# A change to a kernel

A Trainium2 kernel in raw Bass. Each change is traced through the code before it is run; then its result is given, and at the end why.

## The inputs

From the reference program:

~~~python
D_MODEL = 1024
BATCH = 1
SEQ = 256
DEPTH = 2
N_A_LAYERS = DEPTH // 2
N_B_LAYERS = DEPTH - N_A_LAYERS
D_SSM = D_MODEL
SSM_GROUP = 16
N_GROUPS = D_SSM // SSM_GROUP
STATE = 64
N_HEADS = 16
HEAD_DIM = 64
D_ATT = N_HEADS * HEAD_DIM
D_FF = 2816
CONV_W = 3
Q_BLOCK = 128
EPS = 1e-6
DT_MIN = 1e-3
DT_MAX = 1e-1
N_HEADS_A = 16
N_KV_A = 4
HEAD_DIM_A = 64
WINDOW = 128
N_HEADS_B = 8
KEY_DIM_B = 128
VAL_DIM_B = 128
CONV_K = 4
CHUNK = 64
NUM_BUCKETS = 32
MAX_DISTANCE = 128
DN_ALPHA = (2 * DEPTH) ** 0.25
DN_BETA = (8 * DEPTH) ** -0.25
LN_EPS = 1e-5
NORM_EPS = 1e-6
NEG_INF = -1e30
Q_A = N_HEADS_A * HEAD_DIM_A
KV_W = N_KV_A * HEAD_DIM_A
QK_B = N_HEADS_B * KEY_DIM_B
V_B = N_HEADS_B * VAL_DIM_B
CONV_CH = 2 * QK_B + V_B
SPLIT_SIZES = (Q_A, KV_W, KV_W, CONV_CH, N_HEADS_B, N_HEADS_B, V_B, 2 * D_MODEL)
N_IN = sum(SPLIT_SIZES)
SPLIT_POINTS = tuple(int(s) for s in np.cumsum(SPLIT_SIZES)[:-1])
_drawn_inputs = setup_inputs
def setup_inputs(seed=0):
    out = dict(first_inputs(seed))
    for name, value in second_inputs(seed + 1).items():
        if name != "x":
            out[name + "_2"] = value
    return out
def setup_inputs(seed=0):
    import zlib
    import numpy as np
    out = dict(_drawn_inputs(seed))
    spreads = {}
    factors = {'norm_mix': 5.139,
     'norm_ffn': 2.668,
     'norm_kv': 5.112,
     'norm_final': 2.723,
     'ssm_a_re': 8.0,
     'ssm_b_re': 3.231,
     'ssm_b_im': 3.204,
     'ssm_c_re': 3.255,
     'ssm_c_im': 3.207,
     'ffn_conv_b': 7.917,
     'dn_norm_g_2': 6.942,
     'sinks_2': 8.0,
     'rel_bias_2': 3.131}
    for name, (base, spread) in spreads.items():
        noise = np.random.default_rng([zlib.crc32(name.encode()), seed]).standard_normal(out[name].shape)
        drawn = base * np.exp(spread * noise) if base else spread * noise
        out[name] = __import__('jax').numpy.asarray(drawn.astype(out[name].dtype))
    for name, factor in factors.items():
        out[name] = (out[name] * factor).astype(out[name].dtype)
    return out
~~~

## The kernel

This version passes the check below. Parts that the changes do not touch are left out, as marked.

~~~python
import math
from contextlib import ExitStack
import numpy as np
import concourse.bass as bass
from concourse import mybir
F32 = mybir.dt.float32
F32R = mybir.dt.float32r
ALU = mybir.AluOpType
ACT = mybir.ActivationFunctionType
AX_X = mybir.AxisListType.X
P = 128
SEQ = 256
D = 1024
KT = D // P
TT = SEQ // P
D_FF = 2816
FT = D_FF // P
DEPTH = 2
EPS = 1e-6
LN_EPS = 1e-5
NORM_EPS = 1e-6
ALPHA = (2 * DEPTH) ** 0.25
# ... lines 23 to 36 left out
PK, PN = 4, 512
RAW, SPL = 2, 3
TRP = 4
# ... lines 40 to 47 left out
C_ID, C_LE, C_LT, C_GT, C_ONE = (i * P for i in range(5))
# ... lines 49 to 79 left out
def plan():
    panels, gemms = [], {}
# ... lines 82 to 89 left out
        gemms[name] = cols
# ... lines 91 to 94 left out
    def ffn(f, up, down, index):
        add(f"up{f}", up, index, KT, paired(D_FF))
        add(f"down{f}", down, index, FT, straight(D))
# ... lines 98 to 106 left out
    for i in range(DEPTH):
        ffn(2 + 2 * i, "ffn_w13_2", "ffn_w2_2", (i, 0))
        add(f"win{i}", "w_in_2", (i,), KT, straight(3072, 1536) + straight(1536) + straight(3072, 4624))
        for j in range(2):
            add(f"brA{i}_{j}", "w_branch_a_2", (i,), KT, straight(PN, j * PN))
        add(f"brB{i}", "w_branch_b_2", (i,), KT, straight(D))
# ... lines 113 to 118 stand in the diff
    [("ffn_conv_w", 66, 0)],
# ... lines 120 to 123 left out
def build(nc, T, out):
    panels, gemms = plan()
    n_panels = len(panels)
    es = ExitStack()
    with es:
        def sb(name, shape, dt=F32, stack=es):
            return stack.enter_context(nc.sbuf_tensor(name, shape, dt))
        sems = {}
        def sem(name):
            if name not in sems:
                sems[name] = es.enter_context(nc.semaphore(name))
            return sems[name]
        raw = sb("raw", [P, RAW, PK, PN])
        w_hi = sb("w_hi", [P, SPL, PK, PN], F32R)
        w_lo = sb("w_lo", [P, SPL, PK, PN], F32R)
        xT_hi = sb("xT_hi", [P, KT, SEQ], F32R)
        xT_lo = sb("xT_lo", [P, KT, SEQ], F32R)
        x = sb("x", [P, TT, D])
        xn = sb("xn", [P, TT, D])
# ... lines 143 to 146 left out
        stat = sb("stat", [P, TT, 2, 6])
        mv = sb("mv", [P, TT, 2])
        nrm = sb("nrm", [P, 4, TT])
# ... lines 150 to 152 left out
        def const(at, n=P):
            return cst[:, at:at + n]
        ident = const(C_ID)
# ... lines 156 to 199 left out
        hbuf = sb("hbuf", [P, 2, 2, SEQ], F32, s2)
# ... lines 201 to 212 left out
        gates = sb("gates", [P, TT, 2, D], F32, s4)
# ... lines 214 to 226 left out
        L = sb("L", [P, TT, 8, P], F32, s4b)
# ... lines 228 to 239 left out
        trp = [es.enter_context(nc.psum_tensor(f"trp{i}", [P, 512], F32)) for i in range(TRP)]
        ftab_d = nc.dram_tensor("ftab_d", (HEADS, P, P), F32, kind="Internal").ap()
        raw_loaded = [sem(f"raw_loaded{i}") for i in range(RAW)]
        hi_ready, lo_ready, panel_used = sem("hi_ready"), sem("lo_ready"), sem("panel_used")
        acc_ready = sem("acc_ready")
        acc_freed = [sem("acc_freed0"), sem("acc_freed1")]
        use, filled = {}, {}
        n_use = n_fill = 0
        def uses(name, count, gemm=None):
# ... lines 249 to 271 left out
        for half in range(2):
# ... lines 273 to 309 left out
        tsplits = {}
# ... lines 311 to 319 left out
        norms = {n: i for i, n in enumerate(
            ["mix0", "ffn0", "kv", "ffn1", "final"] + [f"ln{j}_{i}" for i in range(DEPTH) for j in range(3)])}
# ... lines 322 to 324 left out
        shifted = {f"ln{j}_{i}": 3 * i + j for i in range(DEPTH) for j in range(3)}
        def gain_of(name):
            c0, c1 = cols[:, 0, :], cols[:, 1, :]
            if name.startswith("ln"):
                j, i = int(name[2]), int(name[4])
                at = (i * 3 + j) * 8
                return c0[:, 48 + at:48 + at + 8], c1[:, at:at + 8]
            at = {"mix0": 0, "mix1": 8, "ffn0": 16, "ffn1": 24, "kv": 32, "final": 96}[name]
            return c0[:, at:at + 8], None
# ... lines 334 to 343 left out
        def bc(ap, axis, n):
            a = ap.unsqueeze(axis)
            shape = list(a.shape)
            shape[axis] = n
            return a.to_broadcast(shape)
        class Steps:
            def __init__(self, eng, name):
                self.eng, self.sem, self.n = eng, sem(name), 0
# ... lines 352 to 354 left out
            def settle(self, but=0):
                self.eng.wait_ge(self.sem, self.n - but)
# ... lines 357 to 364 left out
        def _(sp):
# ... lines 366 to 383 left out
            for p, (w, index, k0, kt, (c0, c1)) in enumerate(panels):
                if p >= n_panels:
                    break
                src = T[w]
                for i in index:
                    src = src[i]
                src = src[k0 * P:(k0 + kt) * P, :].rearrange("(k p) n -> p k n", p=P)
# ... lines 391 to 402 left out
                slot, half = raw[:, p % RAW, 0:kt, :], PN // 2
# ... lines 404 to 413 left out
        def _(pool):
            step = Steps(pool, "pool_steps")
            tt = nc.gpsimd.tensor_tensor
            ts = nc.gpsimd.tensor_scalar
            def do(ins):
                step(ins)
                step.settle()
            for i, ((name, n, first),) in enumerate(COLUMN_TILES[2:], 2):
                pool.dma_start(stage[0:n, i, :], rows_of(name)[first:first + n, :]).then_inc(sem("conv_cols_in"), 16)
# ... lines 423 to 430 stand in the diff
                if name == "final":
                    pool.dma_start(gb[:, 0, :], T["norm_final"].partition_broadcast(P)).then_inc(sem("gain_in"), 32)
                else:
# ... lines 434 to 452 stand in the diff
                if name != "final":
# ... lines 454 to 457 left out
                if n + 1 < len(order) :
# ... lines 459 to 467 stand in the diff
                pool.wait_ge(sem("bias_in"), 16 * (i + 1))
                do(tt(biasU[:, :, :], biasL[:, :, :], bc(const(C_NEGL), 1, HEADS), ALU.add))
                tt(biasL[:, :, :], biasL[:, :, :], bc(const(C_NEGU), 1, HEADS), ALU.add).then_inc(sem("bias_ready"), 1)
                pool.wait_ge(sem("alo_ready"), 2 * (i + 1))
                for t in range(TT):
                    nc.gpsimd.tensor_copy(Ti[:, t], bc(ident, 1, DH)).then_inc(sem("Ti_init"), 1)
                for t in range(TT):
                    pool.wait_ge(sem("decay_exp"), 2 * (TT * i + t + 1))
                    tt(AT[:, t], AT[:, t], bc(const(C_LE), 1, DH), ALU.mult).then_inc(sem("decay_ready"), 1)
                    do(tt(L[:, t], L[:, t], bc(const(C_GT), 1, DH), ALU.mult))
                    tt(L[:, t], L[:, t], bc(sm[:, 0, t, :], 2, P), ALU.mult).then_inc(sem("decay_ready"), 1)
                for lv in range(LEVELS):
                    for t in range(TT):
# ... lines 481 to 487 left out
                        tt(Xm[:, t], L[:, t], bc(const(C_LVL + lv * P), 1, DH), ALU.mult).then_inc(sem("Xm_ready"), 1)
                        if lv == 0:
                            pool.wait_ge(sem("Xm_ready"), TT * LEVELS * i + t + 1)
                            pool.wait_ge(sem("Ti_init"), TT * i + t + 1)
                            tt(Ti[:, t], Ti[:, t], Xm[:, t], ALU.subtract).then_inc(sem("Ti_pairs"), 1)
# ... lines 493 to 502 stand in the diff
            step = Steps(act, "act_steps")
            A = nc.scalar.activation
            act.dma_start(ident, T["const_masks"][:, C_ID:C_ID + P]).then_inc(sem("ident_in"), 16)
            for i, parts in enumerate(COLUMN_TILES[:2]):
                at = 0
                for name, n in parts:
                    act.dma_start(stage[at:at + n, i, :], rows_of(name)[:n, :]).then_inc(sem("cols_in"), 16)
# ... lines 510 to 512 left out
            def split_hi(p):
# ... lines 514 to 516 left out
                if p >= SPL:
                    act.wait_ge(panel_used, p - SPL + 1)
                kt = panels[p][3]
                A(w_hi[:, p % SPL, 0:kt, :], raw[:, p % RAW, 0:kt, :], ACT.Copy).then_inc(hi_ready, 1)
            def gemm(name, evacuate, after=None, columns=None):
                for j, ps in enumerate(gemms[name][:columns]):
                    for p in ps[:-1]:
                        split_hi(p + SPL)
                    evacuate(j, use[name] + j)
# ... lines 526 to 534 stand in the diff
                    act.wait_ge(sem("turned"), n + 1)
                    tr = trp[n % TRP][:, :].rearrange("p (k t) -> p k t", k=2)
                    if gain is None:
                        A(xT_hi[:, 2 * g:2 * g + 2, :], tr, ACT.Copy).then_inc(sem("xhi_ready"), 2)
                        continue
                    for k in range(2):
                        kk = 2 * g + k
                        if bias is None:
                            ins = A(xT_hi[:, kk, :], tr[:, k], ACT.Copy, scale=gain[:, kk:kk + 1])
                        else:
                            ins = A(xT_hi[:, kk, :], tr[:, k], ACT.Identity, scale=gain[:, kk:kk + 1], bias=bias[:, kk:kk + 1])
                        ins.then_inc(sem("xhi_ready"), 1)
            def ffn(f):
                def gate(j, u):
                    hn = f * 11 + j
                    if hn >= 2:
                        act.wait_ge(sem("hlo_ready"), hn - 1)
                    wait_filled(act, u)
                    h = hbuf[:, hn % 2]
                    if f < 2:
                        for n in range(2):
                            c = 2 * j + n
                            ins = A(h[:, n], A4(u)[:, n], ACT.Identity, scale=cols[:, 2 + f, 2 * FT + c:2 * FT + c + 1],
                                    bias=cols[:, 1, 48 + f * FT + c:48 + f * FT + c + 1])
                            ins.then_inc(sem("tap_ready"), 1)
                        act.wait_ge(sem("conv_ready"), 2 * hn + 2)
                        A(h, h, ACT.Silu).then_inc(sem("gate_ready"), 1)
                    else:
                        A(h, A4(u)[:, 0:2], ACT.Silu).then_inc(sem("gate_ready"), 1)
                def hidden(j, u):
                    wait_evacuated(act, u)
                    A(hT_hi[:, 2 * j:2 * j + 2, :], hbuf[:, (f * 11 + j) % 2], ACT.Copy).then_inc(sem("hhi_ready"), 1)
                gemm(f"up{f}", gate, hidden)
                gemm(f"down{f}", lambda j, u: None)
# ... lines 569 to 677 left out
            for q in range(4):
# ... lines 679 to 682 left out
                    act.wait_ge(sem("ylo_ready"), q)
# ... lines 684 to 691 left out
                A(xT_hi[:, 2 * q:2 * q + 2, :], tb[:, :, :], ACT.Copy).then_inc(sem("yhi_ready"), 1)
            def glu(j, u):
                if j >= 2:
                    act.wait_ge(sem("glu_added"), j - 1)
# ... lines 696 to 705 stand in the diff
                if j < 2:
# ... lines 707 to 712 left out
            for half in range(2):
# ... lines 714 to 725 left out
                for n in range(2):
                    i = 2 * half + n
                    A(spS[:, 4 * i:4 * i + 4, :], spS[:, 4 * i:4 * i + 4, :], ACT.Ln, bias=1.0).then_inc(sem("ln_ready"), 1)
# ... lines 729 to 731 left out
            for j in range(2):
                u = use["oT"] + j
# ... lines 734 to 747 stand in the diff
                        wait_filled(act, u)
                        for n in range(4):
                            c = 4 * j + n
                            A(qkT[:, c, :], A4(u)[:, n], ACT.Copy, scale=cols[:, 4 + i, 3 * CONV_T + c:3 * CONV_T + c + 1]).then_inc(sem("tap4_ready"), 1)
                    elif j < CONV_COLS + 2:
                        wait_filled(act, u)
                        c = 4 * (j - CONV_COLS)
                        A(qaT[:, c:c + 4, :], A4(u), ACT.Copy, scale=HD ** -0.5).then_inc(*freed(u))
# ... lines 756 to 796 left out
                def beside(n):
                    j, last, p = side_panel(i, n)
# ... lines 799 to 873 left out
                gemm(f"brA{i}_1", lambda j, u: None)
                tsplit(f"delta_{i}")
# ... lines 876 to 885 stand in the diff
        def _(dve):
            step = Steps(dve, "dve_steps")
            V_ = nc.vector
            def do(ins):
                step(ins)
                step.settle()
            def split_lo(p):
# ... lines 893 to 895 left out
                kt = panels[p][3]
# ... lines 897 to 899 left out
            def gemm(name, evacuate, after=None, hold=0, columns=None):
                last = gemms[name][:columns][-1][-1]
                for j, ps in enumerate(gemms[name][:columns]):
                    for p in ps[:-1]:
                        if p <= last - hold:
                            split_lo(p + SPL)
                    evacuate(j, use[name] + j)
                    if ps[-1] <= last - hold:
                        split_lo(ps[-1] + SPL)
                    if after:
                        after(j, use[name] + j)
                late.extend(range(last - hold + 1 + SPL, last + 1 + SPL))
# ... lines 912 to 914 left out
                late.clear()
# ... lines 916 to 953 stand in the diff
                    ks = slice(2 * g, 2 * g + 2)
                    if gain is None:
                        V_.tensor_tensor(xT_lo[:, ks, :], tr, xT_hi[:, ks, :].bitcast(F32), ALU.subtract).then_inc(sem("xlo_ready"), 2)
# ... lines 957 to 969 stand in the diff
                        return V_.tensor_tensor(xs, xs, A2(u)[:, ts], ALU.add)
                    return V_.scalar_tensor_tensor(xs, xs, scale, A2(u)[:, ts], ALU.mult, ALU.add)
                def evacuate(j, u):
                    if j < len(gemms[name]) - 1:
                        wait_filled(dve, u)
                        if nat is not None:
                            dve.wait_ge(sem("xnat_ready"), naturals[nat] + 1)
                        add(u, j, slice(0, TT)).then_inc(*freed(u))
                        wait_evacuated(dve, u)
                        statistics(j)
                        return
# ... lines 981 to 992 stand in the diff
                    if f < 2:
                        for n in range(2):
                            c = 2 * j + n
                            dve.wait_ge(sem("tap_ready"), 2 * hn + 2)
                            do(V_.scalar_tensor_tensor(h[:, n, 1:], A4(u)[:, n, 0:SEQ - 1], cols[:, 2 + f, FT + c:FT + c + 1], h[:, n, 1:], ALU.mult, ALU.add))
                            V_.scalar_tensor_tensor(h[:, n, 2:], A4(u)[:, n, 0:SEQ - 2], cols[:, 2 + f, c:c + 1], h[:, n, 2:], ALU.mult, ALU.add)\
                                .then_inc(sem("conv_ready"), 1)
                    dve.wait_ge(sem("gate_ready"), hn + 1)
                    V_.tensor_tensor(h, h, A4(u)[:, 2:4], ALU.mult).then_inc(*freed(u))
                def hidden(j, u):
                    hn = f * 11 + j
                    dve.wait_ge(sem("hhi_ready"), hn + 1)
# ... lines 1005 to 1011 stand in the diff
            V_.memset(Bm[ST:P, :, :, :, 0:GH].rearrange("p r k l h -> p (r k l) h"), 0.0).then_inc(sem("Bm_cleared"), 1)
# ... lines 1013 to 1024 left out
            step(V_.reciprocal(pr(9), pr(9)))
# ... lines 1026 to 1035 stand in the diff
            def powers(to, of, n, by):
# ... lines 1037 to 1068 left out
            def input_rows(g):
                ks = slice(8 * g, 8 * g + 8)
# ... lines 1071 to 1118 left out
            for g in range(4):
                output_rows(g)
                dve.wait_ge(sem("bu_copied"), 2 * (g + 1))
                ks = slice(8 * g, 8 * g + 8)
# ... lines 1123 to 1140 left out
            for g in range(4):
                ks = slice(8 * g, 8 * g + 8)
                advance(E[:, :, ks, 1::2], E[:, :, ks, 0::2], bq[:, :, ks, 0::2], A4_, ks)
                dve.sem_inc(sem("E_ready"), 1)
            for q in range(4):
                dve.wait_ge(sem("yhi_ready"), q + 1)
                ks = slice(2 * q, 2 * q + 2)
                V_.tensor_tensor(xT_lo[:, ks, :], tb[:, :, :], xT_hi[:, ks, :].bitcast(F32), ALU.subtract).then_inc(sem("ylo_ready"), 1)
            def glu(j, u):
                dve.wait_ge(sem("glu_gate"), j + 1)
                h = hbuf[:, j % 2]
                V_.tensor_tensor(h, h, A2(u)[:, :, 0:PN // 2], ALU.mult).then_inc(*freed(u))
# ... lines 1153 to 1155 left out
                if j % 2:
# ... lines 1157 to 1167 stand in the diff
            tsplit("mix1", *gain_of("mix1"))
            def diagonal(t, hs):
                return t[:, hs, :].rearrange("p h (b q) -> p h b q", b=3)[:, :, 0::2, :]
            for i in range(4):
                half = i // 2
# ... lines 1173 to 1187 left out
            for i in range(8):
# ... lines 1189 to 1192 left out
                V_.tensor_tensor(zS[:, hs, :], zS[:, hs, :], v, ALU.subtract).then_inc(*freed(u))
                wait_evacuated(dve, u)
                V_.tensor_copy(mv[:, 0, 0:1], zS[:, 2 * i, 0:1]).then_inc(sem("logw_ready"), 1)
            for i in range(8):
                hs = slice(2 * i, 2 * i + 2)
                dve.wait_ge(sem("wexp_ready"), i + 1)
                V_.tensor_tensor(diagonal(zS, hs), diagonal(zS, hs), bc(bc(const(C_LT), 1, 2), 1, 2), ALU.mult).then_inc(sem("w_ready"), 1)
            for j in range(2):
# ... lines 1201 to 1218 stand in the diff
                    if j >= CONV_COLS:
# ... lines 1220 to 1374 left out
                    V_.tensor_tensor(L[:, t], L[:, t], sz[:, t].rearrange("p (h d) -> p h d", d=DK), ALU.mult).then_inc(sem("o_ready"), 1)
# ... lines 1376 to 1386 left out
                V_.tensor_tensor(L[:, 1], L[:, 1], A8(u + 1), ALU.add).then_inc(*freed(u + 1))
# ... lines 1388 to 1393 left out
                gemm(f"brA{i}_1", gate_a(1), hold=2)
# ... lines 1395 to 1400 stand in the diff
                    V_.tensor_tensor(g, g, A2(u), ALU.mult).then_inc(*freed(u))
                    wait_evacuated(dve, u)
                    wait_evacuated(dve, use[f"brA{i}_{j}"])
# ... lines 1404 to 1422 stand in the diff
            def claim(u):
                if u >= 2:
                    pe.wait_ge(acc_freed[u % 2], u // 2)
                return acc[u % 2]
            def product(out, pairs, first, last):
                (ah, al), (bh, bl) = pairs
# ... lines 1429 to 1442 stand in the diff
                            w = (w_hi[:, p % SPL, k, c], w_lo[:, p % SPL, k, c])
                            a = (src[0][:, k0 + k, :], src[1][:, k0 + k, :])
                            ins = product(out[:, n], (w, a), i == 0 and k == 0 and n % 2 == 0, i == len(gemms[name][j]) - 1 and k == kt - 1)
                    if n1 == 4:
                        ins.then_inc(panel_used, 1)
                    else:
                        values(name, j, u, src, p, i)
            def values(name, j, u, src, p, i):
                out = acc[u % 2][:, 512:1024].rearrange("p (t n) -> p t n", t=TT)
                _, _, k0, kt, _ = panels[p]
                for t in range(TT):
                    for k in range(kt):
                        tok = slice(t * P, t * P + P)
                        a = (src[0][:, k0 + k, tok], src[1][:, k0 + k, tok])
# ... lines 1457 to 1463 stand in the diff
                    pe.wait_ge(lo_ready, p + 1)
                    _, _, k0, kt, _ = panels[p]
# ... lines 1466 to 1471 stand in the diff
                        tok = slice(t * P, t * P + P)
                        a = (src[0][:, k0 + k, tok], src[1][:, k0 + k, tok])
                        w = (w_hi[:, p % SPL, k, :], w_lo[:, p % SPL, k, :])
                        ins = product(out[:, t], (a, w), i == 0 and k == 0, last and k == kt - 1)
                        if by_tokens and (t, k) == (0, kt - 1):
# ... lines 1477 to 1492 stand in the diff
                    for k in range(2):
                        for t in range(TT):
# ... lines 1495 to 1506 stand in the diff
            pe.wait_ge(sem("ident_in"), 16)
# ... lines 1508 to 1518 left out
            for i, parts in enumerate(COLUMN_TILES):
                n = sum(q[1] for q in parts)
# ... lines 1521 to 1527 stand in the diff
                a = claim(use["CT"] + r)
# ... lines 1529 to 1533 left out
            mm(a[0:HEADS, 0:P], relb[:, :], bsel[:, :], start=True, stop=True).then_inc(acc_ready, 1)
            def turned_inputs(f):
# ... lines 1536 to 1538 left out
                for k in range(4):
                    for r in range(2):
                        at = (2 * k + r) * P
# ... lines 1542 to 1591 left out
            for f in range(8):
# ... lines 1593 to 1595 left out
                for j in range(Q):
                    for r in range(2):
                        for k in range(4):
                            rows = slice(32 * k, 32 * k + 32)
                            ins = mm(y[rows, :, :, j], CAm[:, f % RING, j, r, k, :], E[:, r, 4 * f + k], start=False, stop=r == 1, skip_group_check=True)
# ... lines 1601 to 1621 stand in the diff
                for h in range(2):
# ... lines 1623 to 1655 left out
            turn_norm("final")
# ... lines 1657 to 1669 stand in the diff
                    for k in range(KT):
# ... lines 1671 to 1700 left out
                def beside(n):
                    j, last, p = side_panel(i, n)
                    pe.wait_ge(lo_ready, p + 1)
                    _, _, k0, kt, _ = panels[p]
# ... lines 1705 to 1807 left out
                wait_evacuated(pe, d + 4)
# ... lines 1809 to 1820 stand in the diff
                    turn_norm(f"ln2_{i}")
# ... lines 1822 to 1836 left out
~~~

## The check

Each version is built for the chip and then run in the instruction-level simulator with its race detector on. The run must end, and the outputs must be finite and agree with the reference within bounds. A version can fail by a data race, a semaphore race, a deadlock, NaN or inf, wrong values, a read of memory that it has not written, or a refusal by the build. The simulator fills memory that was never written with NaN and refuses most reads of bytes that still belong to an earlier tile.

## Change 1, to the kernel above

~~~diff
--- before.py
+++ after.py
@@ -113,6 +113,7 @@
         add(f"wo{i}", "w_out_2", (i,), KT, straight(D))
         ffn(3 + 2 * i, "ffn_w13_2", "ffn_w2_2", (i, 1))
     return panels, gemms
+XN = 3
 COLUMN_TILES = [
     [("norm_mix", 16), ("norm_ffn", 16), ("norm_kv", 8), ("ssm_d", 8), ("ln_g_2", 48), ("norm_final", 8)],
     [("ln_b_2", 48), ("ffn_conv_b", 44)],
@@ -423,8 +424,12 @@
             nc.gpsimd.memset(Bm[0:ST, :, :, :, GH:32].rearrange("p r k l h -> p (r k l) h"), 0.0).then_inc(sem("Bm_cleared"), 1)
             step(nc.gpsimd.memset(nrm[:, 1, :], -0.5))
             step.settle()
-            pool.wait_ge(sem("var_ready"), norms["mix0"] + 1)
-            tt(nrm[:, 3, :], nrm[:, 0, :], nrm[:, 1, :], ALU.pow).then_inc(sem("root_ready"), 1)
+            def inverse_root(name):
+                for t in range(TT):
+                    one = slice(t, t + 1)
+                    pool.wait_ge(sem("var_ready"), TT * norms[name] + t + 1)
+                    tt(nrm[:, 3, one], nrm[:, 0, one], nrm[:, 1, one], ALU.pow).then_inc(sem("root_ready"), 1)
+            inverse_root("mix0")
             pool.wait_ge(sem("ftab_stored"), 16)
             order = list(naturals)
             def load_gain(name):
@@ -434,19 +439,10 @@
                     j, i = int(name[2]), int(name[4])
                     pool.dma_start(gb[:, 0, :], T["ln_g_2"][i, j].partition_broadcast(P)).then_inc(sem("gain_in"), 16)
                     pool.dma_start(gb[:, 1, :], T["ln_b_2"][i, j].partition_broadcast(P)).then_inc(sem("gain_in"), 16)
-            def less_bias(name):
-                bias = gain_of(name)[1]
-                for g in range(4):
-                    n = 4 * tsplits[name] + g
-                    pool.wait_ge(sem("xhi_ready"), 2 * n + 2)
-                    if g >= 2:
-                        pool.wait_ge(sem("xlo_ready"), 2 * (n - 1))
-                    ks = slice(2 * g, 2 * g + 2)
-                    tt(hbuf[:, n % 2], xT_hi[:, ks, :].bitcast(F32), bc(bias[:, ks], 2, SEQ), ALU.subtract).then_inc(sem("less_bias"), 1)
             def natural(name):
                 n = naturals[name]
                 pool.wait_ge(sem("gain_in"), 32 * (n + 1))
-                pool.wait_ge(sem("xn_ready"), TT * (norms[name] + 1))
+                pool.wait_ge(sem("xn_ready"), XN * (norms[name] + 1))
                 for t in range(TT):
                     step(tt(x[:, t, :], xn[:, t, :], gb[:, 0, :], ALU.mult))
                 step.settle()
@@ -459,9 +455,11 @@
                     load_gain(order[n + 1])
             pool.wait_ge(sem("E_ready"), 4)
             load_gain("final")
+            for name in ("ffn0", "kv", "ffn1", "final"):
+                inverse_root(name)
             natural("final")
             for i in range(DEPTH):
-                less_bias(f"ln0_{i}")
+                inverse_root(f"ln0_{i}")
                 natural(f"ln0_{i}")
                 skew = bass.AP(ftab_d.tensor, P - 1, [[P - 1, P], [P * P, HEADS], [1, P]])
                 pool.dma_start(biasL[:, :, :], skew).then_inc(sem("bias_in"), 16)
@@ -493,10 +491,10 @@
                 pool.wait_ge(sem("z_gate"), i + 1)
                 szh = sz[:, :, :].rearrange("p t (h d) -> p (t h) d", d=DK)
                 tt(szh, szh, bc(dng[:, i, :], 1, TT * DH), ALU.mult).then_inc(sem("sz_ready"), 1)
-                less_bias(f"ln1_{i}")
+                inverse_root(f"ln1_{i}")
                 natural(f"ln1_{i}")
+                inverse_root(f"ln2_{i}")
                 if i < DEPTH - 1:
-                    less_bias(f"ln2_{i}")
                     natural(f"ln2_{i}")
         @block.scalar
         def _(act):
@@ -526,9 +524,6 @@
                     split_hi(ps[-1] + SPL)
                     if after:
                         after(j, use[name] + j)
-            def root(name):
-                act.wait_ge(sem("var_ready"), norms[name] + 1)
-                A(nrm[:, 1, :], nrm[:, 0, :], ACT.Sqrt).then_inc(sem("std_ready"), 1)
             def tsplit(name, gain=None, bias=None):
                 for g in range(4):
                     n = 4 * tsplits[name] + g
@@ -696,10 +691,8 @@
                 wait_filled(act, u)
                 A(hbuf[:, j % 2], A2(u)[:, :, PN // 2:PN], ACT.Sigmoid).then_inc(sem("glu_gate"), 1)
             gemm("glu", glu)
-            root("ffn0")
             tsplit("ffn0", *gain_of("ffn0"))
             ffn(0)
-            root("kv")
             tsplit("kv", *gain_of("kv"))
             def kv(j, u):
                 wait_filled(act, u)
@@ -734,14 +727,11 @@
                 wait_filled(act, u)
                 A(xT_hi[:, 4 * j:4 * j + 4, :], A4(u), ACT.Copy).then_inc(sem("ohi_ready"), 1)
             gemm("o", lambda j, u: None)
-            root("ffn1")
             tsplit("ffn1", *gain_of("ffn1"))
             ffn(1)
-            root("final")
             tsplit("final", *gain_of("final"))
             for i in range(DEPTH):
                 ffn(2 + 2 * i)
-                root(f"ln0_{i}")
                 tsplit(f"ln0_{i}", *gain_of(f"ln0_{i}"))
                 def win(j, u):
                     if j < CONV_COLS:
@@ -876,10 +866,8 @@
                 gemm(f"brB{i}", lambda j, u: None)
                 tsplit(f"mixed_{i}")
                 gemm(f"wo{i}", lambda j, u: None)
-                root(f"ln1_{i}")
                 tsplit(f"ln1_{i}", *gain_of(f"ln1_{i}"))
                 ffn(3 + 2 * i)
-                root(f"ln2_{i}")
                 if i < DEPTH - 1:
                     tsplit(f"ln2_{i}", *gain_of(f"ln2_{i}"))
         @block.vector
@@ -916,38 +904,34 @@
             def statistics(c, t0=0, t1=TT):
                 for t in range(t0, t1):
                     step(V_.bn_stats(stat[:, t, c, :], x[:, t, c * PN:c * PN + PN]))
-            def moments(eps, center):
+            def moments(t, eps, center):
+                one = slice(t, t + 1)
                 step.settle()
+                do(V_.bn_aggr(mv[:, t, :], stat[:, t].rearrange("p c s -> p (c s)")))
+                if center:
+                    V_.tensor_scalar(nrm[:, 0, one], mv[:, t, 1:2], eps, None, ALU.add).then_inc(sem("var_ready"), 1)
+                else:
+                    do(V_.tensor_tensor(nrm[:, 2, one], mv[:, t, 0:1], mv[:, t, 0:1], ALU.mult))
+                    V_.scalar_tensor_tensor(nrm[:, 0, one], nrm[:, 2, one], eps, mv[:, t, 1:2], ALU.add, ALU.add).then_inc(sem("var_ready"), 1)
+            def norm(name, center=False):
                 for t in range(TT):
-                    step(V_.bn_aggr(mv[:, t, :], stat[:, t].rearrange("p c s -> p (c s)")))
-                step.settle()
-                if center:
-                    V_.tensor_scalar(nrm[:, 0, :], mv[:, :, 1], eps, None, ALU.add).then_inc(sem("var_ready"), 1)
-                else:
-                    do(V_.tensor_tensor(nrm[:, 2, :], mv[:, :, 0], mv[:, :, 0], ALU.mult))
-                    V_.scalar_tensor_tensor(nrm[:, 0, :], nrm[:, 2, :], eps, mv[:, :, 1], ALU.add, ALU.add).then_inc(sem("var_ready"), 1)
-            def inverse_root(name):
-                dve.wait_ge(sem("std_ready"), norms[name])
-                do(V_.reciprocal(nrm[:, 3, :], nrm[:, 1, :]))
-            def norm(name, eps, center=False):
-                moments(eps, center)
-                inverse_root(name)
-                for t in range(TT):
-                    if center:
-                        ins = V_.tensor_scalar(xn[:, t, :], x[:, t, :], mv[:, t, 0:1], nrm[:, 3, t:t + 1], ALU.subtract, ALU.mult)
-                    else:
-                        ins = V_.tensor_scalar(xn[:, t, :], x[:, t, :], nrm[:, 3, t:t + 1], None, ALU.mult)
-                    ins.then_inc(sem("xn_ready"), 1)
-            def norm_out(name, eps):
-                moments(eps, True)
+                    dve.wait_ge(sem("root_ready"), TT * norms[name] + t + 1)
+                    for c in (slice(0, D),) if t == 0 else (slice(0, PN), slice(PN, D)):
+                        if center:
+                            ins = V_.tensor_scalar(xn[:, t, c], x[:, t, c], mv[:, t, 0:1], nrm[:, 3, t:t + 1], ALU.subtract, ALU.mult)
+                        else:
+                            ins = V_.tensor_scalar(xn[:, t, c], x[:, t, c], nrm[:, 3, t:t + 1], None, ALU.mult)
+                        ins.then_inc(sem("xn_ready"), 1)
+            def norm_out(name):
                 dve.wait_ge(sem("gain_in"), 32 * (naturals[name] + 1))
                 for t in range(TT):
                     step(V_.scalar_tensor_tensor(xn[:, t, :], x[:, t, :], mv[:, t, 0:1], gb[:, 0, :], ALU.subtract, ALU.mult))
-                inverse_root(name)
+                step.settle()
                 for t in range(TT):
+                    dve.wait_ge(sem("root_ready"), TT * norms[name] + t + 1)
                     V_.scalar_tensor_tensor(x[:, t, :], xn[:, t, :], nrm[:, 3, t:t + 1], gb[:, 1, :], ALU.mult, ALU.add).then_inc(sem("out_ready"), 1)
-            def tsplit(name, gain=None, bias=None):
-                for g in range(4):
+            def tsplit(name, gain=None, bias=None, groups=range(4)):
+                for g in groups:
                     n = 4 * tsplits[name] + g
                     dve.wait_ge(sem("xhi_ready"), 2 * n + 2)
                     tr = trp[n % TRP][:, :].rearrange("p (k t) -> p k t", k=2)
@@ -957,13 +941,17 @@
                         continue
                     leading = xT_hi[:, ks, :].bitcast(F32)
                     if bias is not None:
-                        dve.wait_ge(sem("less_bias"), 4 * shifted[name] + g + 1)
+                        for k in range(2):
+                            kk = 2 * g + k
+                            step(V_.tensor_scalar(hbuf[:, n % 2, k], leading[:, k], bias[:, kk:kk + 1], None, ALU.subtract))
                         leading = hbuf[:, n % 2]
                     for k in range(2):
                         kk = 2 * g + k
+                        if bias is not None:
+                            step.settle(1 - k)
                         V_.scalar_tensor_tensor(xT_lo[:, kk, :], tr[:, k], gain[:, kk:kk + 1], leading[:, k],
                                                 ALU.mult, ALU.subtract).then_inc(sem("xlo_ready"), 1)
-            def add_to_x(name, scale=None, nat=None):
+            def add_to_x(name, eps, center=False, scale=None, nat=None):
                 def add(u, j, ts):
                     xs = x[:, ts, j * PN:j * PN + PN]
                     if scale is None:
@@ -981,12 +969,14 @@
                     dve.wait_ge(sem("first_tokens"), residuals[name] + 1)
                     do(add(u, j, slice(0, 1)))
                     statistics(j, 0, 1)
+                    moments(0, eps, center)
                     wait_filled(dve, u)
                     add(u, j, slice(1, TT)).then_inc(*freed(u))
                     wait_evacuated(dve, u)
                     statistics(j, 1)
+                    moments(1, eps, center)
                 return evacuate
-            def ffn(f, scale=None, nat=None):
+            def ffn(f, eps, center=False, scale=None, nat=None):
                 def gate(j, u):
                     hn = f * 11 + j
                     h = hbuf[:, hn % 2]
@@ -1005,7 +995,7 @@
                     ts_ = slice(2 * j, 2 * j + 2)
                     V_.tensor_tensor(hT_lo[:, ts_, :], hbuf[:, hn % 2], hT_hi[:, ts_, :].bitcast(F32), ALU.subtract).then_inc(sem("hlo_ready"), 1)
                 gemm(f"up{f}", gate, hidden)
-                gemm(f"down{f}", add_to_x(f"down{f}", scale, nat), hold=2)
+                gemm(f"down{f}", add_to_x(f"down{f}", eps, center, scale, nat), hold=2)
             tt, ts, stt = V_.tensor_tensor, V_.tensor_scalar, V_.scalar_tensor_tensor
             def pr(i):
                 return par[:, i, :]
@@ -1026,10 +1016,9 @@
             dve.wait_ge(sem("x_in"), 16)
             statistics(0)
             statistics(1)
-            moments(EPS, False)
-            dve.wait_ge(sem("root_ready"), 1)
             for t in range(TT):
-                ts(xn[:, t, :], x[:, t, :], nrm[:, 3, t:t + 1], None, ALU.mult).then_inc(sem("xn_ready"), 1)
+                moments(t, EPS, False)
+            norm("mix0")
             def negated(q0, q1):
                 w = W[:, q0:q1]
                 do(ts(w[:, :, 1:4:2, :], bc(w[:, :, 2, :], 2, 2), -1.0, None, ALU.mult))
@@ -1157,11 +1146,13 @@
                     dve.wait_ge(sem("glu_added"), j + 1)
                     statistics(j // 2)
             gemm("glu", glu, hold=2)
-            norm("ffn0", EPS)
+            for t in range(TT):
+                moments(t, EPS, False)
+            norm("ffn0")
             tsplit("ffn0", *gain_of("ffn0"))
             late_splits()
-            ffn(0)
-            norm("kv", EPS)
+            ffn(0, EPS)
+            norm("kv")
             tsplit("kv", *gain_of("kv"))
             late_splits()
             gemm("kv", lambda j, u: None)
@@ -1201,18 +1192,18 @@
                 u = use["oT"] + j
                 dve.wait_ge(sem("ohi_ready"), j + 1)
                 V_.tensor_tensor(xT_lo[:, 4 * j:4 * j + 4, :], A4(u), xT_hi[:, 4 * j:4 * j + 4, :].bitcast(F32), ALU.subtract).then_inc(*freed(u))
-            gemm("o", add_to_x("o"), hold=2)
-            norm("ffn1", EPS)
+            gemm("o", add_to_x("o", EPS), hold=2)
+            norm("ffn1")
             tsplit("ffn1", *gain_of("ffn1"))
             late_splits()
-            ffn(1)
-            norm("final", EPS)
+            ffn(1, EPS)
+            norm("final")
             tsplit("final", *gain_of("final"))
             late_splits()
             for i in range(DEPTH):
                 last = "final" if i == 0 else f"ln2_{i - 1}"
-                ffn(2 + 2 * i, 2 * ALPHA, last)
-                norm(f"ln0_{i}", 4 * LN_EPS, True)
+                ffn(2 + 2 * i, 4 * LN_EPS, True, 2 * ALPHA, last)
+                norm(f"ln0_{i}", True)
                 tsplit(f"ln0_{i}", *gain_of(f"ln0_{i}"))
                 late_splits()
                 def short_conv(j, u):
@@ -1395,6 +1386,8 @@
                 tsplit(f"delta_{i}")
                 late_splits()
                 def gate_b(j, u):
+                    if j:
+                        tsplit(f"mixed_{i}", groups=range(2))
                     wait_filled(dve, u)
                     dve.wait_ge(sem("gate_b_ready"), i + 1)
                     g = gates[:, :, 1, j * PN:(j + 1) * PN]
@@ -1404,19 +1397,19 @@
                     ga = gates[:, :, 0, j * PN:(j + 1) * PN]
                     V_.tensor_tensor(ga, ga, g, ALU.add).then_inc(sem("mix_ready"), 1)
                 gemm(f"brB{i}", gate_b, hold=2)
-                tsplit(f"mixed_{i}")
+                tsplit(f"mixed_{i}", groups=range(2, 4))
                 late_splits()
-                gemm(f"wo{i}", add_to_x(f"wo{i}", ALPHA, f"ln0_{i}"), hold=2)
-                norm(f"ln1_{i}", LN_EPS, True)
+                gemm(f"wo{i}", add_to_x(f"wo{i}", LN_EPS, True, ALPHA, f"ln0_{i}"), hold=2)
+                norm(f"ln1_{i}", True)
                 tsplit(f"ln1_{i}", *gain_of(f"ln1_{i}"))
                 late_splits()
-                ffn(3 + 2 * i, 2 * ALPHA, f"ln1_{i}")
+                ffn(3 + 2 * i, 4 * LN_EPS, True, 2 * ALPHA, f"ln1_{i}")
                 if i < DEPTH - 1:
-                    norm(f"ln2_{i}", 4 * LN_EPS, True)
+                    norm(f"ln2_{i}", True)
                     tsplit(f"ln2_{i}", *gain_of(f"ln2_{i}"))
                     late_splits()
                 else:
-                    norm_out(f"ln2_{i}", 4 * LN_EPS)
+                    norm_out(f"ln2_{i}")
         @block.tensor
         def _(pe):
             mm = nc.tensor.matmul
@@ -1429,14 +1422,28 @@
                 mm(out, ah, bh, start=first, stop=False, skip_group_check=True)
                 mm(out, ah, bl, start=False, stop=False, skip_group_check=True)
                 return mm(out, al, bh, start=False, stop=last, skip_group_check=True)
-            def features(name, j, u, src, n0=0, n1=4, ready=None):
+            def features(name, j, u, src, n0=0, n1=4, arriving=None):
                 out = A4(u)
                 claim(u)
                 for i, p in enumerate(gemms[name][j]):
                     pe.wait_ge(lo_ready, p + 1)
                     _, _, k0, kt, _ = panels[p]
-                    if ready and j == 0:
-                        ready(k0, kt)
+                    if arriving and j == 0:
+                        for k in range(kt):
+                            arriving.leading(k0 + k)
+                            for w in (w_hi, w_lo):
+                                for n in range(4):
+                                    mm(out[:, n], w[:, p % SPL, k, n * P:n * P + P], src[0][:, k0 + k, :], start=i == k == 0 and w is w_hi and n % 2 == 0,
+                                       stop=False, skip_group_check=True)
+                            if k % 2 == 0:
+                                continue
+                            for kk in (k - 1, k):
+                                arriving.rest(k0 + kk)
+                                for n in range(4):
+                                    ins = mm(out[:, n], w_hi[:, p % SPL, kk, n * P:n * P + P], src[1][:, k0 + kk, :], start=False,
+                                             stop=i == len(gemms[name][j]) - 1 and kk == kt - 1, skip_group_check=True)
+                        ins.then_inc(panel_used, 1)
+                        continue
                     for n in range(n0, n1):
                         for k in range(kt):
                             c = slice(n * P, n * P + P)
@@ -1457,7 +1464,7 @@
                         w = (w_hi[:, p % SPL, k, 256:512], w_lo[:, p % SPL, k, 256:512])
                         ins = product(out[:, t], (a, w), i == 0 and k == 0 and t == 0, i == len(gemms[name][j]) - 1 and k == kt - 1)
                 ins.then_inc(panel_used, 1)
-            def tokens(name, j, u, src, ready=None):
+            def tokens(name, j, u, src, ready=None, arriving=None):
                 out = A2(u)
                 claim(u)
                 for i, p in enumerate(gemms[name][j]):
@@ -1466,6 +1473,24 @@
                     if ready and j == 0:
                         ready(k0, kt)
                     last = i == len(gemms[name][j]) - 1
+                    if arriving and j == 0:
+                        for k in range(kt):
+                            arriving.leading(k0 + k)
+                            for w in (w_hi, w_lo):
+                                for t in range(TT):
+                                    mm(out[:, t], src[0][:, k0 + k, t * P:t * P + P], w[:, p % SPL, k, :], start=i == k == 0 and w is w_hi,
+                                       stop=False, skip_group_check=True)
+                            if k % 2 == 0:
+                                continue
+                            for kk in (k - 1, k):
+                                arriving.rest(k0 + kk)
+                                for t in range(TT):
+                                    ins = mm(out[:, t], src[1][:, k0 + kk, t * P:t * P + P], w_hi[:, p % SPL, kk, :], start=False,
+                                             stop=last and kk == kt - 1, skip_group_check=True)
+                        ins.then_inc(panel_used, 1)
+                        if arriving.between and i == 0:
+                            arriving.between()
+                        continue
                     by_tokens = last and name in residuals and j == len(gemms[name]) - 1
                     order = [(t, k) for t in range(TT) for k in range(kt)] if by_tokens else [(t, k) for k in range(kt) for t in range(TT)]
                     for t, k in order:
@@ -1477,16 +1502,24 @@
                             ins.then_inc(sem("first_tokens"), 1)
                     ins.then_inc(panel_used, 1)
             xT, hT = (xT_hi, xT_lo), (hT_hi, hT_lo)
-            def xT_ready(name):
-                return lambda k0, kt: pe.wait_ge(sem("xlo_ready"), 8 * tsplits[name] + k0 + kt)
+            class Arriving:
+                def __init__(self, name, between=None):
+                    self.at, self.between = 8 * tsplits[name], between
+                def leading(self, k):
+                    pe.wait_ge(sem("xhi_ready"), self.at + k + 1)
+                def rest(self, k):
+                    pe.wait_ge(sem("xlo_ready"), self.at + k + 1)
+            class Driven:
+                between = None
+                def leading(self, k):
+                    pe.wait_ge(sem("yhi_ready"), k // 2 + 1)
+                def rest(self, k):
+                    pe.wait_ge(sem("ylo_ready"), k // 2 + 1)
             def stay_warm(bank, n):
                 for _ in range(n):
                     mm(bank[:, 0:512], ident, cst[:, 0:512], start=True, stop=True, skip_group_check=True)
-            def turn(name, src, ready, value):
-                if name not in ("mix0", "mix1"):
-                    stay_warm(trp[3], 5 if src is xn else 0)
-                pe.wait_ge(sem(ready), value)
-                for g in range(4):
+            def turn(name, src, groups=range(4)):
+                for g in groups:
                     n = 4 * tsplits[name] + g
                     if n >= TRP:
                         pe.wait_ge(sem("xlo_ready"), 2 * (n - TRP + 1))
@@ -1495,12 +1528,22 @@
                             ins = nc.tensor.transpose(trp[n % TRP][:, (2 * k + t) * P:(2 * k + t + 1) * P],
                                                       src[:, t, (2 * g + k) * P:(2 * g + k + 1) * P], ident)
                     ins.then_inc(sem("turned"), 1)
-            def turn_norm(norm_name, name=None):
-                turn(name or norm_name, xn, "xn_ready", TT * (norms[norm_name] + 1))
+            def turn_norm(name):
+                if name != "mix0":
+                    pe.wait_ge(sem("xlo_ready"), 8 * tsplits[name])
+                    stay_warm(trp[3], 2)
+                for t in range(TT):
+                    pe.wait_ge(sem("xn_ready"), XN * norms[name] + t + 1)
+                    for g in range(4):
+                        if t and g == 2:
+                            pe.wait_ge(sem("xn_ready"), XN * norms[name] + XN)
+                        for k in range(2):
+                            ins = nc.tensor.transpose(trp[g][:, (2 * k + t) * P:(2 * k + t + 1) * P], xn[:, t, (2 * g + k) * P:(2 * g + k + 1) * P], ident)
+                        if t:
+                            ins.then_inc(sem("turned"), 1)
             def ffn(f, xname):
-                stay_warm(claim(use[f"up{f}"]), 3 if f >= 2 else 0)
                 for j in range(11):
-                    features(f"up{f}", j, use[f"up{f}"] + j, xT, ready=xT_ready(xname))
+                    features(f"up{f}", j, use[f"up{f}"] + j, xT, arriving=Arriving(xname))
                 for j in range(2):
                     tokens(f"down{f}", j, use[f"down{f}"] + j, hT,
                            lambda k0, kt: pe.wait_ge(sem("hlo_ready"), f * 11 + (k0 + kt) // 2))
@@ -1521,7 +1564,7 @@
                 ins = nc.tensor.transpose(a[:, i * P:i * P + n], stage[0:n, i, :], cst[0:n, C_ID:C_ID + n])
             ins.then_inc(acc_ready, 1)
             turn_norm("mix0")
-            features("ssm_in0", 0, use["ssm_in0"], xT, ready=xT_ready("mix0"))
+            features("ssm_in0", 0, use["ssm_in0"], xT, arriving=Arriving("mix0"))
             features("ssm_in1", 0, use["ssm_in1"], xT)
             pe.wait_ge(sem("ssm_c_in"), 64)
             for r in range(2):
@@ -1601,21 +1644,20 @@
                             if j == Q - 1 and r == 1:
                                 ins.then_inc(sem("across_done"), 1)
             for j in range(4):
-                tokens("glu", j, use["glu"] + j, xT, lambda k0, kt: pe.wait_ge(sem("ylo_ready"), (k0 + kt) // 2))
+                tokens("glu", j, use["glu"] + j, xT, arriving=Driven())
             pe.wait_ge(sem("masks_in"), 32)
             turn_norm("ffn0")
             ffn(0, "ffn0")
             turn_norm("kv")
             for j in range(2):
-                features("kv", j, use["kv"] + j, xT, ready=xT_ready("kv"))
+                features("kv", j, use["kv"] + j, xT, arriving=Arriving("kv"))
             for j in range(2, 4):
                 tokens("kv", j, use["kv"] + j, xT)
-            turn_norm("kv", "mix1")
+            turn("mix1", xn)
             for i in range(8):
                 half = i // 4
                 if i % 4 == 0:
-                    stay_warm(claim(use[f"q{half}"]), 4 if half == 0 else 0)
-                    features(f"q{half}", 0, use[f"q{half}"], xT, ready=xT_ready("mix1"))
+                    features(f"q{half}", 0, use[f"q{half}"], xT, arriving=None if half else Arriving("mix1"))
                     wait_evacuated(pe, use[f"q{half}"])
                 u = use[f"z{half}"] + i % 4
                 a = claim(u)
@@ -1657,13 +1699,12 @@
             for i in range(DEPTH):
                 ffn(2 + 2 * i, "final" if i == 0 else f"ln2_{i - 1}")
                 turn_norm(f"ln0_{i}")
-                stay_warm(claim(use[f"win{i}"]), 3)
                 for j in range(SIDE):
                     u = use[f"win{i}"] + j
                     if j == SIDE - 1:
                         features(f"win{i}", j, u, xT, 0, 2)
                     else:
-                        features(f"win{i}", j, u, xT, ready=xT_ready(f"ln0_{i}"))
+                        features(f"win{i}", j, u, xT, arriving=Arriving(f"ln0_{i}"))
                 pe.wait_ge(sem("bdw_ready"), 1)
                 a = claim(use[f"bd{i}"])
                 for t in range(TT):
@@ -1809,12 +1850,16 @@
                 heads(d + 6, (AT[:, 1], Ti[:, 1]))
                 branch_a(1)
                 pe.wait_ge(sem("gate_columns"), 12 * (i + 1))
-                turn(f"delta_{i}", L[:, :, :, :].rearrange("p t h d -> p t (h d)"), "o_ready", TT * (i + 1))
+                pe.wait_ge(sem("o_ready"), TT * (i + 1))
+                turn(f"delta_{i}", L[:, :, :, :].rearrange("p t h d -> p t (h d)"))
                 for j in range(2):
-                    tokens(f"brB{i}", j, use[f"brB{i}"] + j, xT, xT_ready(f"delta_{i}"))
-                turn(f"mixed_{i}", gates[:, :, 0, :], "mix_ready", 2 * (i + 1))
+                    tokens(f"brB{i}", j, use[f"brB{i}"] + j, xT, arriving=Arriving(f"delta_{i}"))
+                def mixed_half(h):
+                    pe.wait_ge(sem("mix_ready"), 2 * i + h + 1)
+                    turn(f"mixed_{i}", gates[:, :, 0, :], range(2 * h, 2 * h + 2))
+                mixed_half(0)
                 for j in range(2):
-                    tokens(f"wo{i}", j, use[f"wo{i}"] + j, xT, xT_ready(f"mixed_{i}"))
+                    tokens(f"wo{i}", j, use[f"wo{i}"] + j, xT, arriving=Arriving(f"mixed_{i}", lambda: mixed_half(1)))
                 turn_norm(f"ln1_{i}")
                 ffn(3 + 2 * i, f"ln1_{i}")
                 if i < DEPTH - 1:
~~~

### Trace

1. Diff, in order.
- `XN = 3`: new count of `xn_ready` increments per norm.
- Pool: `inverse_root(name)` makes `nrm[:, 3, t]` by `pow`, one token tile at a time (`var_ready`, `root_ready`); `less_bias` goes.
- ACT: `root` and its calls go (`std_ready`).
- DVE: `moments` per t, `norm`/`norm_out` wait on `root_ready`; `tsplit` gains `groups` and forms the biased term in `hbuf` itself; `add_to_x` and `ffn` call `moments`; `gate_b` runs mixed groups 0 and 1 when j is 1, with groups 2 and 3 after the gemm.
- PE: `features`/`tokens` gain an `arriving` path on `xhi_ready`/`xlo_ready` or `yhi_ready`/`ylo_ready`; `turn_norm` works t by t into `trp[0..3]`; `turn` takes groups; `mixed_half(1)` runs between the two panels of `wo` column 0.

2. Do the counts of the norm path agree? `moments` increments `var_ready` once per t, so norm number m yields 2m+1 and 2m+2. Pool waits for `TT * norms[name] + t + 1`, the same numbers, and DVE waits for the same values of `root_ready`. Pool's order is mix0, then ffn0, kv, ffn1, final, then ln0, ln1, ln2 of each i, which is the order of `norms`. The memset of -0.5 in `nrm[:, 1, :]` is settled before the first `pow`, and the only other writer of that row, the ACT `Sqrt`, is removed. Closed by `step.settle()` after the memset.

3. `xn_ready`: t=0 gives one increment and t=1 gives two (columns 0:512 and 512:1024), three in total. For norm 0 PE waits 1, then 2, then 3 at g=2; for norm 5 it waits 16, 17, 18. Groups 0 and 1 read columns below 512, groups 2 and 3 the rest. Pool's `natural` waits for 3(m+1), so `x` is not overwritten before every `norm` read of it is done. `norm_out` adds no `xn_ready`, but it is the last norm. Closed.

4. Can pool hold back something DVE needs for its next root? Before ffn(2), pool runs the four roots, then `natural("final")`, whose `xnat_ready` the down2 evacuation needs, and only then waits for ln0_0. At i=1, `inverse_root("ln2_1")` follows `natural("ln1_1")`. The order fits.

5. Are the `trp` banks safe in the new `turn_norm`? `4 * tsplits[name]` is a multiple of 4, so bank g equals `n % TRP`. The wait `xlo_ready >= 8 * tsplits[name]` covers all DVE reads of the previous split. ACT's reads precede those through `xhi_ready`. Both t parts go to disjoint columns, and `turned` rises only with t=1. By the Trainium skill (PSUM page) starting flags clear bits, not data, so the t=0 part survives. Closed.

6. Is the biased term in `hbuf` complete before use? Two stepped subtractions are issued; k=0 settles to all but one and k=1 to all. The old Pool writer is gone, and DVE reads what DVE wrote after a wait. `leading` holds values already announced by `xhi_ready >= 2n+2`. Closed by `step.settle(1 - k)`.

7. Arithmetic of the `arriving` path: `leading` gives hi·hi and, through w_lo, hi·lo; `rest` gives lo·hi. These are the three products of `product`. Panels with kt=4 (k0=0 or 4) run `rest` at k=1 and k=3, so every k is covered. In `features` `start` falls on n=0 and n=2, one per bank; in `tokens` on t=0 and t=1, one bank each. Closed.

8. Now the mixed split. Panels: `KT` is 8 and `PK` is 4, so brB has two panels per column tile. Name them b0, b1 (j=0) and b2, b3 (j=1). In `plan()` `add(f"wo{i}", ...)` follows `add(f"brB{i}", ...)` directly, so wo column 0 has b4 and b5.

9. DVE in `gemm(f"brB{i}", gate_b, hold=2)`: last = b3, last - hold = b1. For j=0: `split_lo(b2)`, `gate_b(0)`, `split_lo(b3)`. For j=1: b2 is beyond b1, no split; `gate_b(1)`; b3 beyond, no split. Then `late.extend(range(b4, b6))`. So the low parts of b4 and b5 are left for `late_splits()`.

10. Does `gate_b(1)` itself block, since it first waits for `xhi_ready` of mixed groups 0 and 1? PE has b2 and b3 in both halves, finishes brB column 1, then `mixed_half(0)` waits `mix_ready >= 2i+1`, which `gate_b(0)` gave. ACT's brB gemm makes hi of b4 and b5 once b2 and b3 are used, then enters `tsplit(f"mixed_{i}")`; the raw slots of b4 and b5 have been released by both splits of b2 and b3. `turned` rises for groups 0 and 1, ACT writes `xT_hi[:, 0:4]`, DVE writes the matching `xT_lo`, multiplies, and gives `mix_ready` 2i+2. This part moves.

11. Next on DVE:
`tsplit(f"mixed_{i}", groups=range(2, 4))`
`late_splits()`
The first waits for `xhi_ready >= 2n+2` of group 2. ACT gives that only after `act.wait_ge(sem("turned"), n + 1)` for group 2.

12. Who turns group 2? `mixed_half(1)`, passed as `between` in
`arriving=Arriving(f"mixed_{i}", lambda: mixed_half(1))`.
In `tokens` it is called at `if arriving.between and i == 0:`, after panel b4's matmuls. The panel loop opens with `pe.wait_ge(lo_ready, p + 1)`, here b4+1. That count needs `split_lo(b4)`.

13. Is there another source for the low split of b4? The interior of `late_splits` is partly left out, but its only calls after brB come behind the groups 2 and 3 of step 11, and the gemm loop's condition excludes b4. `mixed_half(0)` has turned groups 0 and 1 only. So PE waits for `lo_ready` from DVE; DVE waits for `xhi_ready` from ACT; ACT waits for `turned` from PE. The three waits close a cycle on every schedule, at i=0.

14. Before the change PE turned all four groups ahead of wo, so DVE reached `late_splits()` freely. Do the other `arriving` gemms share the fault? Their `turn_norm` or `turn` completes all groups first, and DVE's tsplit needs no panel from PE, so `late_splits()` follows where the gemm before held splits back. Glu's `Driven` has `between = None`. Only wo is affected.

15. Weighing: the norm counts, bank reuse, biased term and split products close in steps 2 to 7. The cycle of steps 11 to 13 is certain and is met in the first layer of the second part, at wo0. The forecast is a hang there, with no earlier fault found in the printed lines.

Verdict before the run: it deadlocks (chance of passing: 3 in 100).

### Result

The version passed the check. It also gave the right result on a Trainium2 chip.

## Why change 1 passed

A near version deadlocked:

~~~text
DeadlockException: Deadlock detected!
simulate(): machine quiescent with 7 timeline(s) still parked — deadlock:
  Core 0: ACT waits for PE, PE waits for DVE, DVE waits for ACT.
  Core 0: ACT is stuck at I-2413 (EventSemaphore, just before kernel.py:533): turned (Sem146) is 34 and must be >= 35. PE I-14993 (Matmult, kernel.py:1527) would add 1, but comes 4 instructions after I-14989, where PE is stuck; 25 more instructions would add to it.
[cut]
~~~

From that version to this one:

~~~diff
--- before.py
+++ after.py
@@ -1489,4 +1489,6 @@
                                              stop=last and kk == kt - 1, skip_group_check=True)
                         ins.then_inc(panel_used, 1)
+                        if arriving.between and i == 0:
+                            arriving.between()
                         continue
                     by_tokens = last and name in residuals and j == len(gemms[name]) - 1
@@ -1505,10 +1507,9 @@
                     self.at, self.between = 8 * tsplits[name], between
                 def leading(self, k):
-                    if k == 4 and self.between:
-                        self.between()
                     pe.wait_ge(sem("xhi_ready"), self.at + k + 1)
                 def rest(self, k):
                     pe.wait_ge(sem("xlo_ready"), self.at + k + 1)
             class Driven:
+                between = None
                 def leading(self, k):
                     pe.wait_ge(sem("yhi_ready"), k // 2 + 1)
~~~

With `RAW, SPL = 2, 3`, each gemm splits three panels ahead. Let brB be b0 to b3 and wo column 0 be b4 and b5. In `gemm(f"brB{i}", gate_b, hold=2)` column 0 runs `split_lo` for b3 and b4. Only b5 and b6 go to `late`. DVE then waits in `tsplit(f"mixed_{i}", groups=range(2, 4))`, ahead of `late_splits()`.

PE can therefore compute with b4. `if arriving.between and i == 0:` turns groups 2 and 3 right after it, before the loop reaches `pe.wait_ge(lo_ready, p + 1)` for b5. That releases ACT, then DVE, then the late split of b5.

The near version called `between` from `leading` at `k == 4`. That k belongs to b5, so the call came after the wait for b5's low part. Its message names the cycle: ACT waits for PE, PE for DVE, DVE for ACT. `turned` stood at 34 and needed 35. Since 34 = 4 * 8 + 2, two groups of one split were turned and the third was missing, which matches `mixed_0` as the ninth split (likely: the numbering is left out). The printed part of the message does not name PE's semaphore; `lo_ready` for b5 is likely.

The deciding rule comes from the code: the turns must precede the first wait that needs a late split.

The trace in hindsight. Step 9 went wrong. It wrote `split_lo(b2)` and `split_lo(b3)` for column 0 and `range(b4, b6)` for `late`, which takes `SPL` as 2. The printed line is `RAW, SPL = 2, 3`, so `split_lo(ps[-1] + SPL)` with b1 gives b4, and `late.extend(range(last - hold + 1 + SPL, last + 1 + SPL))` gives b5 and b6.

Steps 12 and 13 built on that: the claim that b4 has no low split before `late_splits()` is false, so the cycle does not exist. Step 10 has the same slip: by `act.wait_ge(panel_used, p - SPL + 1)` the high parts of b4 and b5 wait for b1 and b2, and ACT also makes b6 high, after b3, before its tsplit. The last sentence of step 14, that wo is affected, and step 15's certain hang fall with them.

The cycle described is real one panel later, for b5, and only where the turn comes after b5's wait, as in the near version.

To carry over. When work is moved between the panels of a gemm whose splits run ahead, compute from the printed depth and `hold` which panel is the first held back, and check that the moved work comes before PE's wait for that panel.
